# A change to a kernel

A Trainium2 kernel in raw Bass. Each change is traced through the code before it is run; then its result is given, and at the end why.

## The inputs

From the reference program:

~~~python
D_MODEL = 1024
BATCH = 1
SEQ = 512
DEPTH = 1
DEC_BATCH = 8
DEC_SEQ = 8
PAST_LEN = 1024
PAGE_SIZE = 128
HEAD_DIM = 64
MIX_WIDTH = D_MODEL
GROUP_WIDTH = MIX_WIDTH // 4
N_GROUP_HEADS = GROUP_WIDTH // HEAD_DIM
H_RWKV = N_GROUP_HEADS
H_FOX = N_GROUP_HEADS
H_MOBA = N_GROUP_HEADS
H_SB = N_GROUP_HEADS
H_ATT = H_FOX + H_MOBA + H_SB
RWKV_DECAY_RANK = 64
RWKV_A_RANK = 64
RWKV_GATE_RANK = 128
N_RWKV_COLS = 3 * GROUP_WIDTH + RWKV_DECAY_RANK + RWKV_A_RANK + RWKV_GATE_RANK
N_IN = N_RWKV_COLS + 3 * H_ATT * HEAD_DIM + H_FOX
D_FF = 4 * D_MODEL
MOBA_BLOCK = 256
MOBA_TOPK = 3
Q_BLOCK = 128
MOBA_Q_BLOCK = 64
RMS_EPS = 1e-6
RWKV_GN_EPS = 64e-5
RWKV_DECAY_OFFSET = 0.5
FORGET_BIAS = 3.0
POOL_NUM = 5
POOL_DEN = 4
kernel_name = 'hybrid_rwkv7_fox_moba_stickbreaking_step'
~~~

The reference program's inputs, by name, type and shape:

~~~text
x_prompt: float32 [1, 512, 1024]
x_sample: float32 [8, 8, 1024]
cache_kv: float32 [1, 80, 128, 2, 12, 64]
cache_logf: float32 [1, 80, 128, 4]
state_wkv: float32 [1, 8, 4, 64, 64]
state_shift: float32 [1, 8, 1024]
page_table: int32 [8, 8]
attn_norm: float32 [1, 1024]
w_in: float32 [1, 1024, 3332]
rwkv_mu: float32 [1, 1024]
rwkv_w0: float32 [1, 256]
rwkv_w_up: float32 [1, 64, 256]
rwkv_a0: float32 [1, 256]
rwkv_a_up: float32 [1, 64, 256]
rwkv_g_up: float32 [1, 128, 256]
rwkv_k_k: float32 [1, 256]
rwkv_k_a: float32 [1, 256]
rwkv_r_k: float32 [1, 4, 64]
rwkv_gn_w: float32 [1, 256]
rwkv_gn_b: float32 [1, 256]
q_norm: float32 [1, 8, 64]
k_norm: float32 [1, 8, 64]
b_forget: float32 [1, 4]
w_out: float32 [1, 1024, 1024]
mlp_norm: float32 [1, 1024]
w_mlp_up: float32 [1, 1024, 4096]
w_mlp_down: float32 [1, 4096, 1024]
~~~

## The kernel

This version passes the check below. Parts that the changes do not touch are left out, as marked.

~~~python
from contextlib import ExitStack
import numpy as np
import concourse.bass as bass
from concourse import mybir
F32 = mybir.dt.float32
I32 = mybir.dt.int32
F32R = mybir.dt.float32r
ALU = mybir.AluOpType
ACT = mybir.ActivationFunctionType
AX = mybir.AxisListType
D = 1024
SEQ, DB, DT = 512, 8, 8
# ... lines 13 to 88 left out
def build(nc, d, o):
    ctx = ExitStack()
    with ctx:
# ... lines 92 to 116 left out
        Wraw = sb("Wraw", [128, 2, 2048])
# ... lines 118 to 232 left out
        S21 = rc[:, 864:864 + 1024]
        S4 = us[:, 8:16, :].rearrange("p a t -> p (a t)")
# ... lines 235 to 352 left out
        s_sum = sem("s_sum")
        s_hi = sem("s_hi")
        s_lo = sem("s_lo")
# ... lines 356 to 375 left out
        in_raw = [sem(f"in_raw{i}") for i in range(2)]
# ... lines 377 to 421 left out
        NR = 4
        N_T = 4
        mlp = []
        for r in range(NR):
# ... lines 426 to 440 left out
        def quad_of(q):
            return 4 * (q // 8 - 1) + q % 8 if q >= 8 and q % 8 < 4 else None
# ... lines 443 to 465 left out
        def raw_block(q, i, j):
            return mlp_place(Wraw, q)[:, 4 * j:4 * j + 4, i * 128:(i + 1) * 128]
        def raw_pair(i, p):
            q = 8 * (i // 4 + 1) + i % 4
            if p == 1:
                return S21.rearrange("p (f k c) -> p f k c", f=2, k=4)
# ... lines 472 to 475 left out
        def token_order(r, n):
            return (4, 0, 1, 2, 3) if (r, n) != (NR - 1, 1) else (0, 1, 2, 3, 4)
# ... lines 478 to 526 left out
        def turned_at(u):
            return 6 if u < APART else 4
        def is_sb(u):
            return 0 <= u < NU and UNITS[u][1] >= 4
        NA, NG = NU + 2, 4
        NB_G = DB // NG_B
        V_OUT = NB_G * (NPG + 2) - 5
        MIX_AT = ((), (), (0,), (1, 2, 3), (4, 5))
        NU_K = NPG * 3
        NJ = NPG + 1
        L_AT = (2, 6, 10)
        AFTER = {n: [("L", L_AT.index(n))] for n in L_AT}
        ORDER = []
        for n in range(A_FROM):
            ORDER += [("R", n)] + AFTER.get(n, [])
        PLAN = """
            As0 R23 R24 R25 Ap0 Ay0 As1 R26 R27 Ap1 R28 R29 Ay1 As2 R30 R31 R32 R33 R34 R35 R36 R37 R38 Ap2 Ay2 R39
            R40 As3 R41 R42 Ap3 R43 R44 Ay3 R45 R46 As4 R47 R48 Ap4 R49 Ay4 As5 R50 R51 R52 R53 R54 R55 R56 R57 Ap5
            R58 R59 R60 R61 R62 R63 R64 Ay5 As6 R65 Ap6 Ay6 As7 B0 R66 Ap7 R67 R68 B1 Ay7 R69 R70 As8 R71 R72 Ap8
            Ay8 As9 R73 R74 G0 G1 Ap9 G2 K0 G3 K1 G4 Ay9 K2 As10 K3 Ap10 Ay10 K4 As11 K5 Ap11 K6 Ay11 K7 As12 K8
            Ap12 K9 K10 K11 Ay12 K12 K13 As13 K14 Ap13 K15 Ay13 As14 K16 K17 K18 Ap14 K19 Ay14 K20 K21 K22 As15 K23
            N0 S0 Ap15 Ay15 P0 M0 X0 As16 K24 Ap16 K25 K26 Q0 K27 Ay16 X1 K28 K29 As17 K30 Ap17 Ay17 K31 As18 X2 K32
            K33 Ap18 K34 Ay18 K35 K36 As19 V0 K37 K38 V1 Ap19 K39 Ay19 K40 As20 K41 V2 V3 Ap20 Ay20 K42 As21 V4 K43
            Ap21 K44 V5 Ay21 K45 K46 As22 V6 K47 N1 Ap22 V7 Ay22 S1 As23 V8 Ap23 V9 Ay23 P1 As24 Ap24 F0 O0 T0 M1 X3
            Ay24 As25 Q1 Ap25 O1 X4 X5 Ay25 O2 V10 O3 V11 V12 V13 V14 V15 V16 V17 V18 V19 F1 T1
        """
        KINDS = [t.rstrip("0123456789") for t in PLAN.split()]
        ORDER += [(kind, int(t[len(kind):])) for kind, t in zip(KINDS, PLAN.split())]
        PAGES = [(ORDER.index(("K", 3 * s)), "K", s) for s in range(NB_G * NPG)]
        PAGES += [(ORDER.index(("V", g * (NJ + 1) + p + 1)), "V", g * NPG + p) for g in range(NB_G) for p in range(NPG)]
        PAGES = [(kind, s) for at, kind, s in sorted(PAGES)]
        SPARE = {("V", NPG + 4): 4, ("V", NPG + 5): 5, ("V", NPG + 6): 6}
        RING = [x for x in PAGES if x not in SPARE]
        def page_slot(kind, s):
            return SPARE[kind, s] if (kind, s) in SPARE else RING.index((kind, s)) % 4
        def page_home(kind, s):
            return ring4[page_slot(kind, s)]
        def page_wait(eng, kind, s):
            at = page_slot(kind, s)
            same = [x for x in PAGES[:PAGES.index((kind, s)) + 1] if page_slot(*x) == at]
            eng.wait_ge(in_page[at], 64 * len(same))
        def load_pages(eng, kind, s):
            at = page_slot(kind, s)
            g, p = divmod(s, NPG)
            homes = [page_at(eng, (NG_B * g + bb) * NPG + p) for bb in range(NG_B)]
            if at == 4:
                eng.wait_ge(spt_ps, NJ)
            elif at > 4:
                eng.wait_ge(s_ps, NU)
                eng.wait_ge(zn_ps, 2)
            elif RING.index((kind, s)) >= 4:
                was, before = RING[RING.index((kind, s)) - 4]
                if was == "K":
                    eng.wait_ge(kt_ps, 6 * (before + 1))
                else:
                    eng.wait_ge(spv_ps, NJ * (before // NPG) + before % NPG + 1)
            for bb in range(NG_B):
                src = d["cache_kv"][0, homes[bb], :, int(kind == "V"), :, :]
                eng.dma_start(ring4[at][:, bb, :], src.rearrange("n t h c -> (n t) (h c)")).then_inc(in_page[at], 64 // NG_B)
        def load_forgets(eng, first, landed):
            for n in range(first, DB * NPG, 2):
                b, p = divmod(n, NPG)
                eng.dma_start(Call[4 * b:4 * b + 4, p * PAGE:(p + 1) * PAGE],
                              d["logf_t"][page_at(eng, n), :, :].rearrange("n h t -> (n h) t")).then_inc(landed, 16)
        def unit_of(u):
            s, x = divmod(u, 3)
            g, p = divmod(s, NPG)
            return s, g, p, x
        block = ctx.enter_context(nc.Block())
        @block.sync
        def _(sp):
            for i, (t0, nr) in enumerate(TILES):
                sp.dma_start(xin[0:nr, i, :], xrows(i)).then_inc(in_x[i], 16)
                if i == 0:
                    sp.dma_start(cst[:, :], d["cst"]).then_inc(in_cst, 16)
                    sp.dma_start(prm[:, :], d["prm"]).then_inc(in_prm, 16)
            def load_piece(i):
                if i >= 2:
                    sp.wait_ge(*piece_used(i - 2))
                c0, cols = P_COLS[i]
# ... lines 607 to 613 stand in the diff
                    r, i = divmod(q - 2, 8)
                    if i >= 4:
                        n, g = divmod(i - 4, 2)
                        sp.wait_ge(*((y_ps, 10 * r + 5 * n + 1) if g else (dn_used, 4 * r + 2 * n + 1)))
                landed = in_up[q] if q < 2 else in_raw[q % 2]
                sp.dma_start(mlp_place(Wraw, q), mlp[q]).then_inc(landed, 16)
            for n in range(3):
                cols = slice(n * 128, (n + 1) * 128)
                sp.dma_start(piece_raw(0)[:, :, cols], w_in[:, :, cols]).then_inc(in_wp[n], 16)
            load_piece(1)
            sp.dma_start(rc[:, 0:RC_KEPT], d["rc"][:, 0:RC_KEPT]).then_inc(in_rc, 16)
            sp.dma_start(small[:, 128:192], d["shift0"]).then_inc(in_const, 16)
            sp.dma_start(pt_sb[:, :], d["page_table"].rearrange("(o b) n -> o (b n)", o=1)).then_inc(in_const, 16)
            sp.wait_ge(xT_ps, 5)
            sp.dma_start(lora[:, 0:256], d["lora_wa"]).then_inc(in_lora, 16)
            sp.dma_start(lora[:, 256:512], d["rwkv_g_up"][0]).then_inc(in_lora, 16)
            sp.dma_start(knorm, d["k_norm"].rearrange("l h d -> l (h d)").to_broadcast([128, 512])).then_inc(in_kn, 16)
            for i in range(2, 9):
                load_piece(i)
            sp.wait_ge(qkv_ps, 30)
            sp.dma_start(rc[:, RC_KEPT:], d["rc"][:, RC_KEPT:]).then_inc(in_rc, 16)
            sp.dma_start(Wf[:, prompt_c:prompt_c + N_PC], d["pcst"]).then_inc(in_pc, 16)
            sp.dma_start(X4[:, 0:1024], d["s0"]).then_inc(in_s0, 16)
            sp.wait_ge(cT_ready, 1)
            sp.dma_start(sums_out, cT).then_inc(cT_out, 16)
            sp.wait_ge(cT_out, 16)
            for h in range(4):
                sp.dma_start(cb[:, h, :], sums_out[h:h + 1, :].to_broadcast([128, SEQ])).then_inc(in_cb, 16)
            sp.wait_ge(in_const, 16 * 2)
            load_forgets(sp, 0, in_lf)
            sp.wait_ge(c_ps, AT["U", 1] + 1)
            load_pages(sp, "K", 0)
            sp.wait_ge(masked_ready, 2)
            sp.dma_start(rc[:, 0:N_SC], d["sc"]).then_inc(in_sc, 16)
            sp.wait_ge(c_ps, AT["SS", 1] + 1)
            load_pages(sp, "K", 1)
            sp.wait_ge(rw_done, 1)
            for kind, s in PAGES[2:-1]:
                load_pages(sp, kind, s)
            sp.wait_ge(pv_ps, NU)
            sp.dma_start(four(out_raw[1]), w_out_piece(1)).then_inc(in_wo[1], 16)
            load_pages(sp, *PAGES[-1])
            sp.wait_ge(spt_ps, NB_G * NJ)
            for i in range(2, 4):
                sp.dma_start(four(out_raw[i]), w_out_piece(i)).then_inc(in_wo[i], 16)
            sp.wait_ge(stored, 16 * 12)
            sp.wait_ge(yt_ps, NB_G)
            for t in OUT_TILES:
                sp.dma_start(x2[0:TILES[t][1], t, :], xrows(t)).then_inc(in_resid, 16)
            for q in range(2):
                load_mlp(q)
            sp.wait_ge(o_ps, 10)
            for q in range(2, NM):
                load_mlp(q)
            for i, (t0, nr) in enumerate(TILES):
                sp.wait_ge(y_ready, 10 * NR - 4 + i)
                sp.dma_start(orows("y", i, 0, D), x2[0:nr, i, :]).then_inc(y_stored, 16)
            sp.wait_ge(y_stored, 16 * 5)
            sp.wait_ge(stored, 16 * (5 + 5 + 2))
            sp.wait_ge(k_out, 16 * 5)
            sp.wait_ge(k_out1, 16 * 5)
            sp.wait_ge(shift_out, 16 * 2)
        @block.gpsimd
        def _(pool):
            pool.wait_ge(shift_ev, 1)
            pool.dma_start(o["shift_prompt"], shift_sb[0:1, :]).then_inc(shift_out, 16)
            pool.dma_start(o["shift_sample"], shift_sb[1:9, :]).then_inc(shift_out, 16)
            for g in (2, 3):
                pool.wait_ge(qk_normed, 5 * (g + 1))
                for i, (t0, nr) in enumerate(TILES):
                    c0 = (g - 2) * QC
                    pool.dma_start(orows("kv", i, c0, c0 + QC), ring[0:nr, g % 2, i, :]).then_inc((k_out, k_out1)[g - 2], 16)
            pool.wait_ge(qkv_ps, 30)
            pool.wait_ge(in_const, 16 * 2)
            load_forgets(pool, 1, in_lfp)
            pool.wait_ge(qkv_ev, 30)
            for i, (t0, nr) in enumerate(TILES):
                pool.dma_start(orows("kv", i, AW, 2 * AW).rearrange("n (h c) -> n h c", h=2),
                               ring[0:nr, :, i, :]).then_inc(stored, 16)
            pool.wait_ge(logf_ready, 1)
            for i, (t0, nr) in enumerate(TILES):
                pool.dma_start(orows("logf", i, 0, 4), logf[0:nr, 4 * i:4 * i + 4]).then_inc(stored, 16)
            pool.wait_ge(rw_done, 1)
            pool.dma_start(o["wkv_prompt"], X4[:, 3648:3776]).then_inc(stored, 16)
            pool.dma_start(o["wkv_sample"], X4[:, 0:1024]).then_inc(stored, 16)
# ... lines 699 to 704 stand in the diff
            pe.wait_ge(in_cst, 16)
            def turn_row(i):
                t0, nr = TILES[i]
                pe.wait_ge(xs_ready, i + 1)
                if i >= 2:
                    pe.wait_ge(h_f, i - 1)
                base = (i % 2) * 1024
                for k in range(KT):
                    last = turn(PS[:, base + k * 128:base + k * 128 + nr], xs[0:nr, i, k * 128:(k + 1) * 128],
                                ident[0:nr, 0:nr])
                last.then_inc(xT_ps, 1)
            for i in range(4):
                turn_row(i)
            def mm3(out, lhs, rhs, start, stop, skip=False):
                (lH, lL), (rH, rL) = lhs, rhs
                mm(out, lH, rH, start=start, stop=False, skip_group_check=skip)
                mm(out, lH, rL, start=False, stop=False, skip_group_check=skip)
                return mm(out, lL, rH, start=False, stop=stop, skip_group_check=skip)
            def normed(k, t):
                return HR[:, k, t], hL[k // 6][:, k % 6, t]
            def tile(g, t):
                n, i = N_AT[g, t], g + 3
                t0, nr = TILES[t]
                if n >= 4:
                    pe.wait_ge(qkv_ev, n - 3)
                if n == 2:
                    pe.wait_ge(p_ready, 8)
                bank = (n % 4) * 512
                if t == 4:
                    piece_wait(pe, i)
                elif t == 0:
                    pe.wait_ge(g_hi, 3 + i)
                    pe.wait_ge(g_lo, 3 + i)
                for k in range(KT):
                    if t < 4:
                        last = mm3(PS[:, bank:bank + QW[g]], normed(k, slice(t0, t0 + nr)),
                                   (piece_hi(i)[:, k, :], piece_lo(i)[:, k, :]), k == 0, k == KT - 1)
                        continue
                    for rows, c0, c1 in ((slice(0, NS), 0, QH), (slice(64, 64 + NS), QH, QW[g])):
                        last = mm(PS[rows, bank:bank + c1 - c0], hs[k // 6][:, k % 6, :], piece_raw(i)[:, k, c0:c1],
                                  start=(k == 0), stop=(k == KT - 1), skip_group_check=True)
                last.then_inc(qkv_ps, 1)
            def mixed_half(m, a):
                i, c = m // 3, slice((m % 3) * 128, (m % 3 + 1) * 128)
                if m < 3 or m % 3 == 0:
                    pe.wait_ge(g_hi, m + 1 if m < 3 else 3 + i)
                    pe.wait_ge(g_lo, m + 1 if m < 3 else 3 + i)
                if m >= 3:
                    pe.wait_ge(p_ready, m - 2)
                out = pair((m + 1) % 3 + 1)
                for k in range(KT):
                    last = mm3(out[:, a, :], (piece_hi(i)[:, k, c], piece_lo(i)[:, k, c]),
                               normed(k, slice(a * 288, (a + 1) * 288)), k == 0, k == KT - 1)
                return last
            pe.wait_ge(hT_ready, 3)
            mixed_half(0, 0)
            turn_row(4)
            mixed_half(1, 0)
            pe.wait_ge(hT_ready, 5)
            mixed_half(0, 1).then_inc(p_ps, 1)
            mixed_half(1, 1).then_inc(p_ps, 1)
            for m in range(2, 8):
                if m == 7:
                    tile(0, 4)
                mixed_half(m, 0)
                mixed_half(m, 1).then_inc(p_ps, 1)
            def turn_qk(g, tiles):
                for t in tiles:
                    t0, nr = TILES[t]
                    r = g * 5 + t
                    pe.wait_ge(qk_normed, r + 1)
                    if r >= 4:
                        pe.wait_ge(tr_ev, r - 3)
                    base = (4 + r % 4) * 512
                    for j in range(3):
                        last = turn(PS[:, base + j * 128:base + j * 128 + nr],
                                    ring[0:nr, g % 2, t, j * 128:(j + 1) * 128], ident[0:nr, 0:nr])
                    last.then_inc(tr_ps, 1)
            def head_sums(j0, slot_n):
                for a in range(2):
# ... lines 785 to 1223 left out
            def quad(i):
# ... lines 1225 to 1236 left out
                def forms(p):
                    pe.wait_ge(s_hi, N_T + 4 * i + p + 1)
                    pe.wait_ge(s_lo, N_T + 4 * i + p + 1)
# ... lines 1240 to 1248 left out
                if i == 0:
                    pe.wait_ge(s_lo, N_T)
# ... lines 1251 to 1305 left out
            for r in range(1, NR):
# ... lines 1307 to 1310 left out
        def _(act):
            steps = [0]
            def link(ins):
                steps[0] += 1
                ins.then_inc(a_step, 1)
                act.wait_ge(a_step, steps[0])
# ... lines 1317 to 1547 left out
                    act.wait_ge(spv_ps, NJ + 7)
                f(h2H[:, j, 0:SEQ], mixT[:, j, 0:SEQ], ACT.Copy).then_inc(mix_hi, 1)
            for what, i in ORDER:
                if what == "V" and i >= V_OUT:
                    if i == V_OUT:
                        act.wait_ge(zn_ev, 2)
                        split_out(1)
                    for n in MIX_AT[i - V_OUT]:
                        split_mix(n)
                if (what, i) == ("T", NB_G - 1):
                    split_mix(6)
                    split_mix(7)
                if what == "As":
                    if 1 <= i <= NU and not is_sb(i - 1):
                        weigh(i - 1)
                elif what == "Ap":
                    if i >= 2:
                        take_p(i - 2)
                    if is_sb(i):
                        soften(i)
                    if is_sb(i - 1):
                        weigh(i - 1)
                elif what == "R":
                    take_product(i)
                elif (what, i) == ("G", 0):
                    evacuated(act, len(STEPS))
                    f(slot(3), slot(3), ACT.Exp, scale=-0.5).then_inc(gnstd_ready, 1)
                elif what == "K":
                    take_keys(i)
                elif what == "P":
                    softplus(i)
                elif what == "X":
                    if i % 3 < 2:
                        soft_exp(i // 3, i % 3)
                    else:
                        stick_exp(i // 3)
                elif what == "F":
                    take_result(i)
                elif what == "T":
                    place_result(i)
            def split_hi(q):
                if q >= 4:
                    act.wait_ge(*buffer_used(q))
                if q < 2:
                    act.wait_ge(in_up[q], 16)
                else:
                    act.wait_ge(in_raw[q % 2], 16 * (q // 2))
                f(mlp_place(WH, q), mlp_place(Wraw, q), ACT.Copy).then_inc(w_hi, 1)
            split_out(2)
            split_out(3)
            def square_rows(p):
                i = OUT_TILES[p]
                t0, nr = TILES[i]
                act.wait_ge(o_ev, o_taken(p))
                f(xs[0:nr, i, :], x2[0:nr, i, :], ACT.Square, accum_out=ssq[0:nr, i:i + 1]).then_inc(x2_ssq, 1)
                act.wait_ge(x2_ssq, p + 1)
                f(rstd[:, i:i + 1], ssq[:, i:i + 1], ACT.Sqrt, scale=1.0 / D, bias=eps).then_inc(x2_std, 1)
            def split_h2(p):
                t0, nr = TILES[OUT_TILES[p]]
                act.wait_ge(h2_f, p + 1)
                f(h2H[:, :, t0:t0 + nr], h2f[:, p % 2, :, 0:nr], ACT.Copy).then_inc(h2_hi, 1)
            split_hi(0)
            square_rows(0)
            split_hi(1)
            square_rows(1)
            for p in range(2, 4):
                split_h2(p - 2)
                square_rows(p)
            split_h2(2)
            split_h2(3)
            square_rows(4)
            split_h2(4)
            def square_u(row, r, u, us_row):
                f(u, r, ACT.Square)
                f(us_row, r[:, SEQ:T], ACT.Square)
                f(u_high(row), r, ACT.Square).then_inc(u_hi, 1)
            def form_hi(i, p):
                r, j = i // 4 + 1, i % 4
                q = 8 * r + j
                act.wait_ge(*pair_free(i, p))
# ... lines 1628 to 1634 stand in the diff
                    ins = f(form_pair(WH, p), raw_pair(i, p), ACT.Copy)
                ins.then_inc(s_hi, 1)
            def copy_p1(i):
                act.wait_ge(g_ps, 7 * i + 1)
                if i:
                    act.wait_ge(c_sum, 4 * (i - 1) + 1)
                f(P1c, PS[:, quad_bank(i, 0) * 512:quad_bank(i, 0) * 512 + 288], ACT.Copy).then_inc(x_copied, 1)
            def relu_last(i):
                act.wait_ge(c_sum, 4 * i + 3)
                link(f(relu[:, 0, 288:T], relu[:, 0, 288:T], ACT.Relu))
            def relu_first(i):
                act.wait_ge(g_ps, 7 * i + 5)
                f(relu[:, 1, 0:288], PS[:, quad_bank(i, 0) * 512:quad_bank(i, 0) * 512 + 288], ACT.Relu).then_inc(x_copied, 1)
            def relu_crossed(i):
                act.wait_ge(c_sum, 4 * i + 4)
                link(f(crossed, crossed, ACT.Relu))
                act.wait_ge(x_copied, 2 * i + 2)
            def square_quad(i, odd):
                r, j = i // 4 + 1, i % 4
                f0 = 2 * j + odd
                act.wait_ge(u_lo, 8 * r + 2 * j)
                if j == 0:
                    act.wait_ge(y_ps, 10 * r)
                square_u(f0, relu[:, 1 - odd, :], uf[:, 1 - odd, :], us[:, f0, :])
            for n in range(8):
                act.wait_ge(u_ps, n + 1)
                f(halves(relu[:, n % 2, :]), pair(n % 4), ACT.Relu).then_inc(u_relu, 1)
                act.wait_ge(u_relu, n + 1)
                if n >= 2:
                    act.wait_ge(u_lo, n - 1)
                square_u(n, relu[:, n % 2, :], uf[:, n % 2, :], us[:, n, :])
                if n % 2:
                    split_hi(n // 2 + 2)
                if n >= 4:
                    act.wait_ge(s_sum, n - 3)
                    src = t_block(Tf, (6, 5, 6, 7)[n - 4])
                    f(t_block(TF, n - 4), src, ACT.Copy).then_inc(s_hi, 1)
            split_hi(6)
            split_hi(7)
            form_hi(0, 0)
            form_hi(0, 1)
            for r in range(1, NR):
                for j in range(4):
                    i = 4 * (r - 1) + j
                    if j == 0:
                        form_hi(i, 2)
                    form_hi(i, 3)
                    if j:
                        relu_crossed(i - 1)
                        square_quad(i - 1, 1)
                    copy_p1(i)
                    if j:
                        square_quad(i - 1, 0)
                    if j < 3:
                        form_hi(i + 1, 0)
                        form_hi(i + 1, 1)
                    else:
                        split_hi(8 * r + 4)
                    relu_last(i)
                    relu_first(i)
                    if j < 3:
                        form_hi(i + 1, 2)
                relu_crossed(i)
                square_quad(i, 1)
                square_quad(i, 0)
                for at in range(5, 8):
                    split_hi(8 * r + at)
                if r < NR - 1:
                    form_hi(i + 1, 0)
                    form_hi(i + 1, 1)
        @block.vector
        def _(dve):
            steps = [0]
            def link(ins):
                steps[0] += 1
                ins.then_inc(v_step, 1)
                dve.wait_ge(v_step, steps[0])
            tt, ts, stt = nc.vector.tensor_tensor, nc.vector.tensor_scalar, nc.vector.scalar_tensor_tensor
            copy, red, recip = nc.vector.tensor_copy, nc.vector.tensor_reduce, nc.vector.reciprocal
            ttr = nc.vector.tensor_tensor_reduce
            MUL, ADD, SUB, MAX, MIN = ALU.mult, ALU.add, ALU.subtract, ALU.max, ALU.min
# ... lines 1716 to 1736 left out
            def rows_low(i):
                t0, nr = TILES[i]
                dve.wait_ge(h_hi, i + 1)
                for n, k in enumerate((slice(0, 6), slice(6, 8))):
                    ins = tt(hL[n][:, :, t0:t0 + nr], hf[:, i % 2, k, 0:nr], HR[:, k, t0:t0 + nr].bitcast(F32), SUB)
                ins.then_inc(hT_ready, 1)
            def piece_low(i):
# ... lines 1744 to 1746 left out
                tt(piece_lo(i), piece_raw(i), piece_hi(i).bitcast(F32), SUB).then_inc(g_lo, 1)
            def first_low(n):
                dve.wait_ge(g_hi, n + 1)
                c = slice(n * 128, (n + 1) * 128)
                tt(piece_lo(0)[:, :, c], piece_raw(0)[:, :, c], piece_hi(0)[:, :, c].bitcast(F32), SUB).then_inc(g_lo, 1)
# ... lines 1752 to 1772 left out
            def mix(m):
# ... lines 1774 to 1776 left out
                tt(x[:, 1:SEQ], p[:, 0:SEQ - 1], p[:, 1:SEQ], SUB).then_inc(v_step, 1)
                ts(x[:, 0:1], p[:, 0:1], -1.0, None, MUL).then_inc(v_step, 1)
                tt(xs4[:, :, 1:DT], ps4[:, :, 0:DT - 1], ps4[:, :, 1:DT], SUB).then_inc(v_step, 1)
                tt(xs4[:, :, 0:1], shift0[:, m, :].unsqueeze(2), ps4[:, :, 0:1], SUB).then_inc(v_step, 1)
# ... lines 1781 to 1881 left out
            link(tt(slot(1), slot(0), slot(8), SUB))
            for a in range(2):
                for s, n, w in ((slot(0)[:, a, 0:SEQ], 8, CH), (slot(0)[:, a, SEQ:T], 8, DT)):
# ... lines 1885 to 1887 left out
                    ins = tt(y, x[:, :, w - 1:w].to_broadcast([128, n, w]), x, SUB)
# ... lines 1889 to 1953 left out
            def rwkv_steps():
                for kind, dst, m in (("LT", 0, R_SU), ("L", 2, None), ("ArbT", 11, R_IU), ("LkT", 7, R_SU), ("ArkT", 12, R_IU)):
                    for a in range(2):
                        src = take(kind, a)
                        if kind == "L":
                            dve.wait_ge(in_rc, 32)
                            link(tt(chunked(dst)[:, a], r3(src), mask64(R_L1), MUL))
                            tt(chunked(dst)[:, a], id64, chunked(dst)[:, a], SUB).then_inc(c_ev, 1)
# ... lines 1962 to 1967 left out
                for kind, dst in (("Vt", 14), ("KQt", 15), ("BEt", 17), ("KEt", 18)):
                    for a in range(2):
                        if kind in ("Vt", "KQt"):
                            if kind == "Vt":
                                link(tt(chunked(8)[:, a], chunked(0)[:, a], mask64(R_L1T), MUL))
                                link(tt(chunked(8)[:, a], id64, chunked(8)[:, a], SUB))
# ... lines 1974 to 1977 left out
                for lev in range(5):
# ... lines 1979 to 1983 left out
                    for k, x in ((("dX", 2), ("dXT", 8)) if lev < 4 else (("dXT", 8),)):
                        for a in range(2):
# ... lines 1986 to 1988 left out
                            tt(slot(x)[:, a, :], slot(x)[:, a, :], src, SUB).then_inc(c_ev, 1)
# ... lines 1990 to 2198 left out
            def mix_low(n):
# ... lines 2200 to 2203 left out
                tt(h2L[:, j, 0:SEQ], mixT[:, j, 0:SEQ], h2H[:, j, 0:SEQ].bitcast(F32), SUB).then_inc(mix_lo, 1)
            def first_out_low(h):
                dve.wait_ge(o_hi, 1)
                c = slice(h * 1024, (h + 1) * 1024)
                ins = tt(out_lo[1][:, c], out_raw[1][:, c], out_hi[1][:, c].bitcast(F32), SUB)
# ... lines 2209 to 2258 left out
            def out_low(i):
                dve.wait_ge(o_hi, i)
                dve.wait_ge(o_ps, OUTS.index((0, 1)) + 1)
                tt(out_lo[i], out_raw[i], out_hi[i].bitcast(F32), SUB).then_inc(o_lo, 1)
# ... lines 2263 to 2273 left out
                p, g = OUTS[n]
                t = OUT_TILES[p]
                t0, nr = TILES[t]
                dve.wait_ge(o_ps, n + 1)
                add_product(x2[0:nr, t, g * 512:(g + 1) * 512], o_bank(p, g), nr).then_inc(o_ev, 1)
            def split_lo(q):
                if q >= 4:
                    dve.wait_ge(*buffer_used(q))
                dve.wait_ge(w_hi, split_at(q))
                tt(mlp_place(WL, q), mlp_place(Wraw, q), mlp_place(WH, q).bitcast(F32), SUB).then_inc(w_lo, 1)
            def scale_rows(p):
                i = OUT_TILES[p]
                t0, nr = TILES[i]
                dve.wait_ge(x2_std, p + 1)
                link(recip(rstd[:, i:i + 1], rstd[:, i:i + 1]))
                ts(xs[0:nr, i, :], x2[0:nr, i, :], rstd[0:nr, i:i + 1], None, MUL).then_inc(x2s_ready, 1)
            def take_h2(p):
                t0, nr = TILES[OUT_TILES[p]]
                dve.wait_ge(h2_ps, p + 1)
                h = h2f[:, p % 2, :, 0:nr]
                if p >= 2:
                    dve.wait_ge(h2_hi, p - 1)
                for k in (0, 4):
                    ins = tt(h[:, k:k + 4, :], PS[:, h2_at(p, k):h2_at(p, k) + 512].rearrange("p (k t) -> p k t", k=4)[:, :, 0:nr],
                             prm[:, C_MN + k:C_MN + k + 4].unsqueeze(2).to_broadcast([128, 4, nr]), MUL)
                ins.then_inc(h2_f, 1)
            def h2_low(p):
                t0, nr = TILES[OUT_TILES[p]]
                h = h2f[:, p % 2, :, 0:nr]
                dve.wait_ge(h2_hi, p + 1)
                tt(h2L[:, :, t0:t0 + nr], h, h2H[:, :, t0:t0 + nr].bitcast(F32), SUB).then_inc(h2_ready, 1)
            for n in range(4):
                take_output(n)
            take_output(4)
            split_lo(0)
            scale_rows(0)
            take_output(5)
            split_lo(1)
            for p in range(1, 4):
                if p == 1:
                    take_h2(0)
                scale_rows(p)
                if p > 1:
                    take_h2(p - 1)
                take_output(5 + p)
                h2_low(p - 1)
            take_h2(3)
            take_output(9)
            h2_low(3)
            scale_rows(4)
            take_h2(4)
            h2_low(4)
            def square_low(m, f, u):
                dve.wait_ge(u_hi, m + 1)
                tt(u_low(f), u, u_high(f).bitcast(F32), SUB).then_inc(u_lo, 1)
            def h2_raw(n, j, a):
                return tt(t_block(Tf, n), h2_block(h2H, j, a).bitcast(F32), h2_block(h2L, j, a).bitcast(F32), ADD)
            def t_diff(n, x, y):
                return tt(t_block(Tf, n), t_block(Tf, x), t_block(Tf, y), SUB)
            def t_low(n, x):
                dve.wait_ge(s_hi, n)
                tt(t_block(TF, n + 3), t_block(Tf, x), t_block(TF, n - 1).bitcast(F32), SUB).then_inc(s_lo, 1)
            def turn_forms(n):
                if n == 1:
                    link(h2_raw(3, 0, 1))
                    link(h2_raw(7, 0, 0))
                    t_diff(6, 3, 7).then_inc(s_sum, 1)
                    dve.wait_ge(s_sum, 1)
                    t_low(1, 6)
                elif n == 2:
                    link(h2_raw(7, 1, 1))
                    t_diff(5, 7, 6).then_inc(s_sum, 1)
                    dve.wait_ge(s_sum, 2)
                elif n == 3:
                    t_diff(6, 7, 3).then_inc(s_sum, 1)
                    dve.wait_ge(s_sum, 3)
                    link(h2_raw(3, 1, 0))
                    t_low(3, 6)
                else:
                    t_diff(7, 3, 5).then_inc(s_sum, 1)
# ... lines 2354 to 2370 stand in the diff
                    ins = tt(form(WL, 6), S4.rearrange("p (k c) -> p k c", k=4), form(WH, 6).bitcast(F32), SUB)
                else:
                    ins = tt(form_pair(WL, p), raw_pair(i, p), form_pair(WH, p).bitcast(F32), SUB)
                ins.then_inc(s_lo, 1)
            def partial_sums(i):
                r, j = i // 4 + 1, i % 4
                X, Z, Y, B = (PS[:, quad_bank(i, n) * 512:quad_bank(i, n) * 512 + 288] for n in range(4))
                dve.wait_ge(x_copied, 2 * i + 1)
                dve.wait_ge(g_ps, 7 * i + 3)
                if i:
                    dve.wait_ge(c_sum, 4 * i)
                tt(U2, Z, P1c, ADD).then_inc(c_sum, 1)
                dve.wait_ge(c_sum, 4 * i + 1)
                tt(U3, Y, U2, ADD).then_inc(c_sum, 1)
                dve.wait_ge(c_sum, 4 * i + 2)
                dve.wait_ge(g_ps, 7 * i + 4)
                dve.wait_ge(u_hi, 8 * r + 2 * j)
                tt(relu[:, 0, 288:T], B, U3, ADD).then_inc(c_sum, 1)
            def crossed_sums(i):
                dve.wait_ge(g_ps, 7 * i + 7)
                src = PS[:, quad_bank(i, 2) * 512:(quad_bank(i, 2) + 2) * 512].rearrange("p (r t) -> p r t", r=2)[:, :, 0:288]
                tt(crossed, src, U2.unsqueeze(1).to_broadcast([128, 2, 288]), ADD).then_inc(c_sum, 1)
            def quad_low(i):
                r, j = i // 4 + 1, i % 4
                for odd in (1, 0):
                    square_low(8 * r + 2 * j + 1 - odd, 2 * j + odd, uf[:, 1 - odd, :])
            def take_down(r, n):
                for at, t in enumerate(token_order(r, n)):
                    t0, nr = TILES[t]
                    dve.wait_ge(y_ps, 10 * r + 5 * n + at + 1)
                    add_product(x2[0:nr, t, n * 512:(n + 1) * 512], y_bank(r, n, at), nr).then_inc(y_ready, 1)
            for n in range(8):
                square_low(n, n, uf[:, n % 2, :])
                if n % 2:
                    split_lo(n // 2 + 2)
                if n >= 4:
                    turn_forms(n - 3)
            for r in range(NR):
                if r:
                    for j in range(4):
                        i = 4 * (r - 1) + j
                        if j == 0:
                            form_lo(i, 2)
# ... lines 2414 to 2421 stand in the diff
                        if j < 3:
                            for p in range(3):
                                form_lo(i + 1, p)
                        else:
                            split_lo(8 * r + 4)
                    crossed_sums(i)
                    quad_low(i)
                    split_lo(8 * r + 5)
                split_lo(8 * r + 6)
# ... lines 2431 to 2437 stand in the diff
def _channels(a, n):
    return np.ascontiguousarray(np.asarray(a).reshape(n, 128).T)
def kernel(**inputs):
    import concourse.bacc as bacc
    from concourse.bass_utils import run_bass_kernel_spmd
    v = {k: np.ascontiguousarray(a) for k, a in inputs.items()}
    cst, rc, sc, pcst = constants()
    prm = np.zeros((128, N_PRM), np.float32)
    for name, c, n in (("attn_norm", C_AN, 8), ("mlp_norm", C_MN, 8), ("rwkv_mu", C_MU, 8), ("rwkv_w0", C_W0, 2),
                       ("rwkv_a0", C_A0, 2), ("rwkv_k_k", C_KK, 2), ("rwkv_k_a", C_KA, 2), ("rwkv_r_k", C_RK, 2),
                       ("rwkv_gn_w", C_GW, 2), ("rwkv_gn_b", C_GB, 2), ("q_norm", C_QN, 4)):
        prm[:, c:c + n] = _channels(v[name], n)
    prm[:, C_QN + 4:C_QN + 6] = 1
    prm[:, C_BM:C_BM + DB] = (np.arange(128)[:, None] % 64 // DT == np.arange(DB)[None, :])
    prm[:, C_BF:C_BF + 4] = v["b_forget"]
    arrays = {n: v[n] for n in ("x_prompt", "x_sample", "cache_kv", "page_table", "w_in", "rwkv_g_up", "k_norm",
                                "w_out", "w_mlp_up", "w_mlp_down")}
    arrays["logf_t"] = np.ascontiguousarray(v["cache_logf"][0].transpose(0, 2, 1))
    arrays["lora_wa"] = np.concatenate([v["rwkv_w_up"][0], v["rwkv_a_up"][0]], axis=0)
    arrays["shift0"] = np.ascontiguousarray(v["state_shift"][0].reshape(DB, 8, 128).transpose(2, 1, 0).reshape(128, 64))
    arrays["s0"] = np.ascontiguousarray(v["state_wkv"][0].reshape(DB, 2, 2, HD, HD).transpose(2, 4, 1, 0, 3).reshape(128, 1024))
    arrays.update(cst=cst, rc=rc, sc=sc, pcst=pcst, prm=prm)
    arrays = {n: np.ascontiguousarray(a) for n, a in arrays.items()}
    outs = {"y_prompt": (SEQ, D), "y_sample": (NS, D), "kv_prompt": (SEQ, 2 * AW), "kv_sample": (NS, 2 * AW),
            "logf_prompt": (SEQ, 4), "logf_sample": (NS, 4), "wkv_prompt": (128, 128), "wkv_sample": (128, 1024),
            "shift_prompt": (1, N_RW), "shift_sample": (DB, N_RW)}
    nc = bacc.Bacc("TRN2", target_bir_lowering=False, num_devices=1)
    d = {n: nc.dram_tensor(f"in_{n}", a.shape, mybir.dt.from_np(a.dtype), kind="ExternalInput").ap()
         for n, a in arrays.items()}
    o = {n: nc.dram_tensor(f"out_{n}", s, F32, kind="ExternalOutput").ap() for n, s in outs.items()}
    build(nc, d, o)
    r = run_bass_kernel_spmd(nc, [{f"in_{n}": a for n, a in arrays.items()}], core_ids=[0]).results[0]
    g = {n: np.asarray(r[f"out_{n}"]) for n in outs}
    wkv_p = g["wkv_prompt"].reshape(2, HD, 2, HD).transpose(2, 0, 3, 1).reshape(1, 1, 4, HD, HD)
    wkv_s = g["wkv_sample"].reshape(2, HD, 2, DB, HD).transpose(3, 2, 0, 4, 1).reshape(1, DB, 4, HD, HD)
    return (g["y_prompt"].reshape(1, SEQ, D), g["y_sample"].reshape(DB, DT, D),
            g["kv_prompt"].reshape(1, 1, SEQ, 2, H_ATT, HD), g["kv_sample"].reshape(1, DB, DT, 2, H_ATT, HD),
            g["logf_prompt"].reshape(1, 1, SEQ, 4), g["logf_sample"].reshape(1, DB, DT, 4),
            np.ascontiguousarray(wkv_p), np.ascontiguousarray(wkv_s),
            g["shift_prompt"].reshape(1, 1, N_RW), g["shift_sample"].reshape(1, DB, N_RW))
~~~

## The check

Each version is built for the chip and then run in the instruction-level simulator with its race detector on. The run must end, and the outputs must be finite and agree with the reference within bounds. A version can fail by a data race, a semaphore race, a deadlock, NaN or inf, wrong values, a read of memory that it has not written, or a refusal by the build. The simulator fills memory that was never written with NaN and refuses most reads of bytes that still belong to an earlier tile.

## Change 1, to the kernel above

~~~diff
--- before.py
+++ after.py
@@ -607,7 +607,7 @@
                 sp.dma_start(piece_raw(i), w_in[:, :, c0:c0 + cols]).then_inc(in_w[i % 2], 16)
             def load_mlp(q):
                 if q >= 4 and quad_of(q - 2) is not None:
-                    sp.wait_ge(s_lo, N_T + 4 * quad_of(q - 2) + 3)
+                    sp.wait_ge(s_lo, N_T + 4 * quad_of(q - 2) + 4)
                 elif q >= 4:
                     sp.wait_ge(w_hi, split_at(q - 2))
                     sp.wait_ge(w_lo, split_at(q - 2))
@@ -699,6 +699,19 @@
             pool.wait_ge(zn_ps, 2)
             pool.wait_ge(zn_ev, 2)
             pool.dma_start(four(out_raw[0]), w_out_piece(0)).then_inc(in_wo[0], 16)
+            tt = nc.gpsimd.tensor_tensor
+            ADD, SUB = ALU.add, ALU.subtract
+            s1, s2 = S21[:, 512:1024].rearrange("p (k c) -> p k c", k=4), S21[:, 0:512].rearrange("p (k c) -> p k c", k=4)
+            for i in range(4 * (NR - 1)):
+                q = 8 * (i // 4 + 1) + i % 4
+                pool.wait_ge(s_lo, N_T + 4 * i)
+                pool.wait_ge(in_raw[q % 2], 16 * (q // 2))
+                tt(s1, raw_block(q, 1, 0), raw_block(q, 1, 1), ADD).then_inc(s_sum, 1)
+                pool.wait_ge(s_sum, N_T + 4 * i + 1)
+                tt(raw_block(q, 1, 0), raw_block(q, 0, 0), raw_block(q, 1, 0), SUB).then_inc(s_sum, 1)
+                tt(s2, s1, raw_block(q, 0, 0), SUB).then_inc(s_sum, 1)
+                pool.wait_ge(s_sum, N_T + 4 * i + 3)
+                tt(S4.rearrange("p (k c) -> p k c", k=4), raw_block(q, 0, 1), s2, SUB).then_inc(s_sum, 1)
         @block.tensor
         def _(pe):
             mm, turn = nc.tensor.matmul, nc.tensor.transpose
@@ -1628,7 +1641,7 @@
                 if p == 2:
                     act.wait_ge(in_raw[q % 2], 16 * (q // 2))
                 else:
-                    act.wait_ge(s_sum, N_T + 3 * i + (1, 2, 0, 3)[p])
+                    act.wait_ge(s_sum, N_T + 4 * i + (2, 3, 0, 4)[p])
                 if p == 3:
                     ins = f(form(WH, 6), S4.rearrange("p (k c) -> p k c", k=4), ACT.Copy)
                 else:
@@ -2354,17 +2367,6 @@
                     dve.wait_ge(s_sum, 4)
                     t_low(2, 5)
                     t_low(4, 7)
-            def sum_forms(i):
-                r, j = i // 4 + 1, i % 4
-                q = 8 * r + j
-                s1, s2 = S21[:, 512:1024].rearrange("p (k c) -> p k c", k=4), S21[:, 0:512].rearrange("p (k c) -> p k c", k=4)
-                dve.wait_ge(s_lo, N_T + 4 * i)
-                dve.wait_ge(in_raw[q % 2], 16 * (q // 2))
-                link(tt(s1, raw_block(q, 1, 0), raw_block(q, 1, 1), ADD))
-                tt(raw_block(q, 1, 0), raw_block(q, 0, 0), raw_block(q, 1, 0), SUB).then_inc(s_sum, 1)
-                tt(s2, s1, raw_block(q, 0, 0), SUB).then_inc(s_sum, 1)
-                dve.wait_ge(s_sum, N_T + 3 * i + 2)
-                tt(S4.rearrange("p (k c) -> p k c", k=4), raw_block(q, 0, 1), s2, SUB).then_inc(s_sum, 1)
             def form_lo(i, p):
                 dve.wait_ge(s_hi, N_T + 4 * i + p + 1)
                 if p == 3:
@@ -2414,8 +2416,6 @@
                         else:
                             crossed_sums(i - 1)
                         form_lo(i, 3)
-                        if j < 3:
-                            sum_forms(i + 1)
                         if j:
                             quad_low(i - 1)
                         partial_sums(i)
@@ -2431,7 +2431,6 @@
                 take_down(r, 0)
                 split_lo(8 * r + 7)
                 if r < NR - 1:
-                    sum_forms(4 * r)
                     form_lo(4 * r, 0)
                     form_lo(4 * r, 1)
                 take_down(r, 1)
~~~

### Trace

1. Hunks in order.
 - `load_mlp`: the quad branch waits `s_lo` at `N_T + 4*quad + 4`, was `+ 3`. It guards `Wraw` slot q%2.
 - Pool block: a new loop of 12 trips (`4 * (NR - 1)`), four `tensor_tensor` each. It reads and writes `Wraw` blocks, S21 (in `rc`) and S4 (in `us`), waits on `s_lo`, `in_raw` and `s_sum`, and increments `s_sum` four times.
 - `form_hi`: the `s_sum` target becomes `N_T + 4*i + (2, 3, 0, 4)[p]`.
 - Vector: `sum_forms` and its two call sites go. Its `link`, its waits on `s_lo`, `in_raw`, `s_sum` and three `s_sum` increments go with it.

2. Names and operands. `raw_block`, `S21`, `S4`, `NR`, `N_T` and `in_raw` are defined in `build` ahead of the blocks, and `ALU` is global. Each operand is a [128, 4, 128] fp32 view in SBUF. No PSUM operand appears, so the rule in the Trainium skill's PSUM page that GpSimd cannot touch PSUM is respected. Output and inputs have equal shapes; S21's halves are 512 wide and S4 is 8*64 = 512. No new memory is allocated.

3. `s_sum` now has two incrementing engines. Can a Pool increment mix with Vector's first four? Vector gives 1 to 4 in `turn_forms`. `s_lo` reaches 4 only through `t_low(1)`, `t_low(3)`, `t_low(2)`, `t_low(4)`; the last two follow `dve.wait_ge(s_sum, 4)`. Pool trip 0 waits `s_lo >= N_T + 0 = 4`, so its increments come after all of Vector's. ACT's wait `s_sum >= 4` at n=7 precedes its fourth `s_hi`, and `t_low(4)` waits `s_hi >= 4`. No old wait is still pending when Pool raises the count to 5.

4. Values by trip. i=0: s1 gives 5, wait 5, the block write gives 6, s2 gives 7, wait 7, S4 gives 8. ACT waits 6, 7 and 8 for p = 0, 1, 3. i=5: Pool starts at 24, s1 gives 25, then 26, 27, 28; ACT waits 26, 27, 28. i=11: 49 to 52, ACT waits 50, 51, 52. Trip i+1 needs `s_lo >= N_T + 4*(i+1)`, meaning `form_lo(i, 3)` is done, which needs `s_hi` from `form_hi(i, 3)`, after ACT's waits. Counts of different trips therefore cannot meet one another's waits.

5. Could 6 be reached with the block write unfinished and s2 finished? Both are Pool instructions over the same 128 partitions. Per the Trainium skill's GPSIMD page, a core starts N+1 only after its share of N, and an instruction completes when all eight cores are done. All eight done with s2 implies all eight done with the block write. The same page warns about reading partitions another core wrote; these ops stay within their own partitions, and the read of s1 and the read of s2 each have a semaphore wait anyway.

6. Hazards inside a trip. The first op reads block (1,0), the second overwrites it: `pool.wait_ge(s_sum, N_T + 4 * i + 1)` separates them. The second op uses (1,0) as in1 and output at identical addresses, as the removed code did. The old `link` on s1 is replaced by that wait. S4 reads s2 behind the wait for `+ 3`.

7. Readers of the results. `form_hi(i,1)` reads S21, both halves, at 4i+7: s1 and s2 done. p=3 reads S4 at 4i+8. For p=0, the target `+ 2` matches the block write, as the old 1 did. p=2 has the `in_raw` wait and no `s_sum` wait, but ACT issues p 0, then 1, then 2, so Pool's write to (1,0) is already behind an observed count. On Vector, `form_lo` waits `s_hi >= N_T + 4*i + p + 1`, which carries ACT's `s_sum` wait. The removed Vector `in_raw` wait is covered by the same chain, since Pool and ACT both waited on it.

8. Reuse of S21 and S4. Trip i+1 writes s1, s2 and S4 only after `form_lo(i, 3)`; that follows `form_lo(i,1)` on Vector's queue and both ACT copies through `s_hi`. The `s_lo` wait closes this reuse.

9. Reuse of `Wraw`. Formerly `+ 3` sufficed because the S4 op preceded `form_lo(i,2)` on one queue. Now S4's read of `raw_block(q, 0, 1)` may still run when `form_lo(i,2)` finishes. With `+ 4` the load of q+2 waits for `form_lo(i,3)`, which waits for the ACT copy that waits 4i+8, after S4. i=0, q=8: load 10 waits `s_lo >= 8`. q=11: load 13 waits `N_T + 12 + 4 = 20`. That also keeps the increment of q+2 away from Pool's `in_raw` wait on q; at q=8 that wait is 64, from loads 2, 4, 6, 8.

10. Does `+ 4` deadlock? Load 10 needs `form_lo(0,3)`, thus S4 of trip 0, which needs only load 8. Trip 1 needs load 9, which waits on q=7 splits; trip 2 needs load 10. In round 1, j=2, `form_lo(2,3)` opens load 12, and ACT issues `split_hi(12)` only at j=3. `form_lo(3,3)` opens load 13, with its split after that. Trip 4 needs load 16, behind splits of 14, which ACT and Vector issue before `form_hi(4,0)` and `form_lo(4,0)`. Each wait points backwards.

11. Earlier start of trips 0, 4 and 8. Formerly they followed `take_down(r, 0)` and `split_lo(8r+7)`. Pool can now start once load 8r+8 lands, after `split_lo(8r+6)`. Do the skipped steps use S21 or S4? `take_down` writes x2 from PSUM, and `split_lo` touches WL, WH and Wraw slot 1; the trip uses slot 0. Earlier readers of `rc` and `us` reach Pool through Vector's `s_lo` and through the split waits SP made before the load. ACT writes `us` rows 0 to 7, S4 is rows 8 to 15. The body of `add_product` and other aliases of these regions are left out, so nothing is claimed of them.

12. Forecast. No fault was found. The riskiest new access is Pool's late read of `raw_block(q, 0, 1)` against the next load into that slot; the line `sp.wait_ge(s_lo, N_T + 4 * quad_of(q - 2) + 4)` closes it. The earlier start at round ends is the remaining uncertainty. The version should pass.

Verdict before the run: it passes the check (chance of passing: 87 in 100).

### Result

The version passed the check. It also gave the right result on a Trainium2 chip.

## Why change 1 passed

A near version failed with a data race:

~~~text
RaceCondition: Single-core race (core 0)
WRITE(Wraw) without proper synchronization with prior op READ(Wraw) which is Pool instruction #66, but this WRITE is only synchronized with Pool instructions through #65. The current op is SDMA packets on HWDGE queue of SP (qSPDynamicHW) engines 0,1,2,3,4,5,6,7,8,9,10,11,12,13,14,15 (#211 on engine 0).
Prior Instruction I-3109 :  PL TensorTensor wait:S[s_sum]>=7 out=[dt.float32@us_set+512:[[2304, 128], [1, 512]]] in=[dt.float32@Wraw_set+1024:[[4096, 128], [256, 4], [1, 128]], dt.float32@rc_set+864:[[2112, 128], [1, 512]]] op=AluOpType.subtract  update:S[s_sum]++1
[cut]
~~~

From that version to this one:

~~~diff
--- before.py
+++ after.py
@@ -608,5 +608,5 @@
             def load_mlp(q):
                 if q >= 4 and quad_of(q - 2) is not None:
-                    sp.wait_ge(s_lo, N_T + 4 * quad_of(q - 2) + 3)
+                    sp.wait_ge(s_lo, N_T + 4 * quad_of(q - 2) + 4)
                 elif q >= 4:
                     sp.wait_ge(w_hi, split_at(q - 2))
~~~

The riskiest place is `Wraw` reuse. The fourth Pool op of each trip reads `raw_block(q, 0, 1)` while the load of q+2 waits to overwrite that slot.

The near version waited for `N_T + 4 * quad_of(q - 2) + 3`. Its message names Pool #66, waiting `s_sum>=7`. That is `N_T + 4 * i + 3` at i=0, the op writing S4 and reading `Wraw` at offset 1024. The SP write was ordered only through #65, the s2 op. The load is likely q=10, which the message does not name. At `s_lo >= 7` it follows `form_lo(0, 2)`, hence `form_hi(0, 2)`, which follows `form_hi(0, 1)` and its wait for `s_sum` 7. Nothing there waits for S4.

At +4 the load needs `s_lo >= 8`. `form_lo(0, 3)` waits `s_hi` 8, and `form_hi(0, 3)` waits `s_sum` 8, which is S4's own increment.

In the first kernel +3 was enough because `sum_forms` ran its S4 op on Vector ahead of `form_lo`. The rule comes from the code and the message: an overwriting load must be ordered behind the completion of its last compute reader, here by a wait on a count that implies it. Whether +3 corrupts data on a chip is not run.

The trace in hindsight. The forecast was right. Step 9 decided it: it found S4's late read of `raw_block(q, 0, 1)` and followed +4 back to count 4i+8; the message shows that same read racing under +3.

Step 10, "which needs only load 8", is false: trip 0 also waits `s_lo >= 4` from `pool.wait_ge(s_lo, N_T + 4 * i)`. Step 10 also left out load 16's further wait: for q-2 = 14, `dn_used` must reach 7, and its increments are in left-out lines.

Step 11 rested on left-out lines for `add_product` and aliases, and step 7 on the unprinted `raw_pair` case for p=2. The pass settles those doubts for the simulator, and the chip run gave the right result.

To carry over. When a buffer read moves to another engine, check that the wait guarding the next load into that buffer implies the moved read has completed, since the old count may have relied on the former engine's queue.
